# Third input buffer for the SSM block loop, with the block loads issued one block earlier

A Trainium2 kernel in raw Bass, reviewed for correctness before it was run.

## The reference

~~~python
import math
import jax, jax.numpy as jnp
from jax import lax
import numpy as np
D_MODEL = 1024
BATCH = 1
SEQ = 1024
DEPTH = 1
D_POOL = D_MODEL
POOL_WINDOWS = (2, 4, 8, 16)
POOL_GROUPS = len(POOL_WINDOWS)
POOL_GROUP_WIDTH = D_POOL // POOL_GROUPS
D_SSM = D_MODEL
SSM_GROUP = 16
SSM_GROUPS = D_SSM // SSM_GROUP
SSM_STATE = 64
DT_MIN = 1e-3
DT_MAX = 1e-1
RMS_EPS = 1e-6
IN_SPLITS = (D_POOL, 2 * D_POOL, 2 * D_POOL + D_SSM, 2 * D_POOL + 2 * D_SSM,
             2 * D_POOL + 2 * D_SSM + D_MODEL)
IN_COLS = 2 * D_POOL + 2 * D_SSM + 2 * D_MODEL
kernel_name = 'hybrid_pool_s5_gated_block'
def rmsnorm(x, gain):
    xf = x.astype(jnp.float32)
    y = xf * lax.rsqrt(jnp.mean(xf * xf, axis=-1, keepdims=True) + RMS_EPS)
    return (y * gain.astype(jnp.float32)).astype(x.dtype)
def causal_pool_mixer(u, pool_w, pool_scale):
    bsz, seq, _ = u.shape
    uf = u.astype(jnp.float32)
    csum = jnp.cumsum(uf, axis=1)
    pos = jnp.arange(1, seq + 1, dtype=jnp.float32)[None, :, None]
    pooled = []
    for g, w in enumerate(POOL_WINDOWS):
        cs = csum[..., g * POOL_GROUP_WIDTH:(g + 1) * POOL_GROUP_WIDTH]
        lagged = jnp.pad(cs, ((0, 0), (w, 0), (0, 0)))[:, :seq]
        count = jnp.minimum(pos, float(w))
        pooled.append((cs - lagged) / count)
    pooled = (jnp.concatenate(pooled, axis=-1) - uf).astype(u.dtype)
    pooled = pooled.reshape(bsz, seq, POOL_GROUPS, POOL_GROUP_WIDTH)
    mixed = jnp.einsum('blgc,gcd->blgd', pooled, pool_w).reshape(bsz, seq, D_POOL)
    return mixed * pool_scale
def _complex_linear_combine(e1, e2):
    ar1, ai1, br1, bi1 = e1
    ar2, ai2, br2, bi2 = e2
    ar = ar2 * ar1 - ai2 * ai1
    ai = ar2 * ai1 + ai2 * ar1
    br = ar2 * br1 - ai2 * bi1 + br2
    bi = ar2 * bi1 + ai2 * br1 + bi2
    return (ar, ai, br, bi)
def s5_mixer(u, a_re, a_im, log_dt, b_re, b_im, c_re, c_im, d_skip, glu_w, glu_b):
    bsz, seq, _ = u.shape
    uf = u.astype(jnp.float32).reshape(bsz, seq, SSM_GROUPS, SSM_GROUP)
    dt = jnp.exp(log_dt.astype(jnp.float32))[:, None]
    lam_re = jnp.minimum(a_re.astype(jnp.float32), -1e-4)
    lam_im = a_im.astype(jnp.float32)
    mag = jnp.exp(lam_re * dt)
    abar_re = mag * jnp.cos(lam_im * dt)
    abar_im = mag * jnp.sin(lam_im * dt)
    den = lam_re * lam_re + lam_im * lam_im
    num_re = abar_re - 1.0
    f_re = (num_re * lam_re + abar_im * lam_im) / den
    f_im = (abar_im * lam_re - num_re * lam_im) / den
    f_re, f_im = f_re[:, :, None], f_im[:, :, None]
    bb_re = f_re * b_re - f_im * b_im
    bb_im = f_re * b_im + f_im * b_re
    bu_re = jnp.einsum('blgh,gph->blgp', uf, bb_re)
    bu_im = jnp.einsum('blgh,gph->blgp', uf, bb_im)
    a_seq_re = jnp.broadcast_to(abar_re[None, None], (1, seq, SSM_GROUPS, SSM_STATE))
    a_seq_im = jnp.broadcast_to(abar_im[None, None], (1, seq, SSM_GROUPS, SSM_STATE))
    _, _, s_re, s_im = lax.associative_scan(
        _complex_linear_combine, (a_seq_re, a_seq_im, bu_re, bu_im), axis=1)
    y = (jnp.einsum('blgp,ghp->blgh', s_re, c_re)
         - jnp.einsum('blgp,ghp->blgh', s_im, c_im)
         + d_skip * uf)
    y = jax.nn.gelu(y.reshape(bsz, seq, D_SSM).astype(u.dtype))
    return y * jax.nn.sigmoid(y @ glu_w + glu_b)
def hybrid_layer(x, c, w_ada, b_ada, norm_pre, norm_post, w_in, pool_w, pool_scale,
                 a_re, a_im, log_dt, b_re, b_im, c_re, c_im, d_skip, glu_w, glu_b,
                 w_branch_pool, w_branch_ssm, w_out):
    mod = jax.nn.silu(c) @ w_ada + b_ada
    shift, scale, gate = jnp.split(mod, 3, axis=-1)
    h = rmsnorm(x, norm_pre) * (1.0 + scale[:, None, :]) + shift[:, None, :]
    proj = h @ w_in
    u_pool, z_pool, u_ssm, z_ssm, g_pool, g_ssm = jnp.split(proj, list(IN_SPLITS), axis=-1)
    y_pool = causal_pool_mixer(u_pool, pool_w, pool_scale) * jax.nn.silu(z_pool)
    y_ssm = s5_mixer(u_ssm, a_re, a_im, log_dt, b_re, b_im, c_re, c_im, d_skip,
                     glu_w, glu_b) * jax.nn.silu(z_ssm)
    merged = (jax.nn.sigmoid(g_pool) * (y_pool @ w_branch_pool)
              + jax.nn.sigmoid(g_ssm) * (y_ssm @ w_branch_ssm))
    out = merged @ w_out
    return x + gate[:, None, :] * rmsnorm(out, norm_post)
def setup_inputs(seed: int = 0) -> dict:
    key = jax.random.key(seed)
    ks = jax.random.split(key, 24)
    f32 = jnp.float32
    def nrm(k, shape, s):
        return jax.random.normal(k, shape, f32) * s
    G, P, H = SSM_GROUPS, SSM_STATE, SSM_GROUP
    n_idx = jnp.arange(P, dtype=f32)
    return {
        'x': nrm(ks[0], (BATCH, SEQ, D_MODEL), 1.0),
        'c': nrm(ks[1], (BATCH, D_MODEL), 1.0),
        'w_ada': nrm(ks[2], (DEPTH, D_MODEL, 3 * D_MODEL), 0.5 * D_MODEL ** -0.5),
        'b_ada': nrm(ks[3], (DEPTH, 3 * D_MODEL), 0.02),
        'norm_pre': 1.0 + nrm(ks[4], (DEPTH, D_MODEL), 0.02),
        'norm_post': 1.0 + nrm(ks[5], (DEPTH, D_MODEL), 0.02),
        'w_in': nrm(ks[6], (DEPTH, D_MODEL, IN_COLS), D_MODEL ** -0.5),
        'pool_w': nrm(ks[7], (DEPTH, POOL_GROUPS, POOL_GROUP_WIDTH, POOL_GROUP_WIDTH),
                      POOL_GROUP_WIDTH ** -0.5),
        'pool_scale': 1.0 + nrm(ks[8], (DEPTH, D_POOL), 0.02),
        'ssm_a_re': -0.5 + nrm(ks[9], (DEPTH, G, P), 0.01),
        'ssm_a_im': math.pi * n_idx + nrm(ks[10], (DEPTH, G, P), 0.01),
        'ssm_log_dt': jax.random.uniform(ks[11], (DEPTH, G), f32,
                                         math.log(DT_MIN), math.log(DT_MAX)),
        'ssm_b_re': nrm(ks[12], (DEPTH, G, P, H), (2 * H) ** -0.5),
        'ssm_b_im': nrm(ks[13], (DEPTH, G, P, H), (2 * H) ** -0.5),
        'ssm_c_re': nrm(ks[14], (DEPTH, G, H, P), P ** -0.5),
        'ssm_c_im': nrm(ks[15], (DEPTH, G, H, P), P ** -0.5),
        'ssm_d': nrm(ks[16], (DEPTH, G, H), 0.5),
        'glu_w': nrm(ks[17], (DEPTH, D_SSM, D_SSM), D_SSM ** -0.5),
        'glu_b': nrm(ks[18], (DEPTH, D_SSM), 0.02),
        'w_branch_pool': nrm(ks[19], (DEPTH, D_POOL, D_MODEL), D_POOL ** -0.5),
        'w_branch_ssm': nrm(ks[20], (DEPTH, D_SSM, D_MODEL), D_SSM ** -0.5),
        'w_out': nrm(ks[21], (DEPTH, D_MODEL, D_MODEL), D_MODEL ** -0.5),
    }
def reference(x, c, w_ada, b_ada, norm_pre, norm_post, w_in, pool_w, pool_scale,
              ssm_a_re, ssm_a_im, ssm_log_dt, ssm_b_re, ssm_b_im, ssm_c_re, ssm_c_im,
              ssm_d, glu_w, glu_b, w_branch_pool, w_branch_ssm, w_out):
    for layer in range(DEPTH):
        x = hybrid_layer(x, c, w_ada[layer], b_ada[layer], norm_pre[layer], norm_post[layer],
                         w_in[layer], pool_w[layer], pool_scale[layer],
                         ssm_a_re[layer], ssm_a_im[layer], ssm_log_dt[layer],
                         ssm_b_re[layer], ssm_b_im[layer], ssm_c_re[layer], ssm_c_im[layer],
                         ssm_d[layer], glu_w[layer], glu_b[layer],
                         w_branch_pool[layer], w_branch_ssm[layer], w_out[layer])
    return x
_drawn_inputs = setup_inputs
def setup_inputs(seed=0):
    import zlib
    import numpy as np
    out = dict(_drawn_inputs(seed))
    spreads = {}
    factors = {'norm_pre': 6.655,
     'norm_post': 22.46,
     'pool_scale': 25.821,
     'ssm_a_re': 64.0,
     'ssm_a_im': 43.256,
     'ssm_log_dt': 50.68,
     'ssm_b_re': 61.04,
     'ssm_b_im': 61.2,
     'ssm_c_re': 59.496,
     'ssm_c_im': 61.12,
     'glu_w': 6.216,
     'glu_b': 64.0}
    for name, (base, spread) in spreads.items():
        noise = np.random.default_rng([zlib.crc32(name.encode()), seed]).standard_normal(out[name].shape)
        drawn = base * np.exp(spread * noise) if base else spread * noise
        out[name] = __import__('jax').numpy.asarray(drawn.astype(out[name].dtype))
    for name, factor in factors.items():
        out[name] = (out[name] * factor).astype(out[name].dtype)
    return out
~~~

## The kernel before

This version passed the check below.

Parts that the change does not touch are left out, as marked.

~~~python
from contextlib import ExitStack
import concourse.bass as bass
from concourse import mybir
from concourse.alu_op_type import AluOpType as ALU
ACT = mybir.ActivationFunctionType
F32 = mybir.dt.float32
F32R = mybir.dt.float32r
I32 = mybir.dt.int32
P = 128
D = 1024
KT = D // P
SEQ = 1024
CH = 8
NC = SEQ // CH
HALF = 512
G = 64
SG = 16
NS = 64
GB = P // SG
WINDOWS = (2, 4, 8, 16)
LEVELS = 4
EPS = 1e-6
CF = 80
IO = 32
TILE = 4096
HOST = [("gs", n) for n in range(4)] + [("us", 0)]
# ... lines 27 to 34 left out
FIRST = [("gs", n) for n in range(KT)] + [("zs", 0)]
PAIRS = [("us", a) for a in range(0, KT, 2)] + [("gp", a) for a in range(0, KT, 2)] + [("zs", a) for a in (1, 3, 5)]
PAIRS += [("zp", 4), ("zp", 0), ("zp", 2)]
NP = len(PAIRS)
FILL = {0: [("zs", 7)], 4: [("zp", 6)], 7: [("zp", 7)]}
USES, JOBS = list(FIRST), list(FIRST)
# ... lines 41 to 52 left out
USE = {u: p for p, u in enumerate(USES)}
JOB = {u: j for j, u in enumerate(JOBS)}
X_TILES_ACT, X_TILES_DVE = ((0, 1, 3), (4, 6, 7)), ((2,), (5,))
XT_ORDER = (2, 0, 1, 3, 4, 5, 6, 7)
SLOT = [j if j < 3 else (j - 1) % 2 for j in range(len(JOBS))]
SPLIT = {u: s for s, u in enumerate([u for u in USES if u[0] != "ga"])}
P1, P2, P6, P5, P3, P4, P7 = range(7)
S_ORDER = []
# ... lines 61 to 63 left out
S_POS = {u: n for n, u in enumerate(S_ORDER)}
W_ORDER = [(0, i) for i in range(7)]
# ... lines 66 to 68 left out
W_POS = {u: n for n, u in enumerate(W_ORDER)}
RING = 8
def ring_slot(j, i):
    return (7 * j + i + 1) % RING
CHUNKS = [("cos", 0), ("sin", 0)]
# ... lines 74 to 89 left out
def half_pi_parts():
# ... lines 91 to 93 left out
    for bits in (10, 22, 34):
        n = rest // (unit << (34 - bits))
        parts.append(n / 2 ** bits)
        rest -= n * (unit << (34 - bits))
    return parts + [rest / (unit << 34)]
# ... lines 99 to 109 left out
def build(nc, x, c_d, cols_d, consts_d, a_re_d, a_im_d, log_dt_d, bc_d, w_ada_d, wstream_d, pool_d, w_out_d, out):
    ctx = ExitStack()
    with ctx:
        def sem(name):
            return ctx.enter_context(nc.semaphore(name))
        def psum(name):
            return ctx.enter_context(nc.psum_tensor(name, [P, 2 * HALF], F32))
        cur = [-(-nc.sbuf_base // 64) * 64]
        def at(name, shape, offset, dt=F32):
            return nc.alloc_sbuf_tensor_at(name, shape, dt, offset=offset)
# ... lines 120 to 124 left out
        def new(name, shape, dt=F32):
            t = at(name, shape, cur[0], dt)
            cur[0] += nbytes(shape)
            return t
        big = [P, KT, SEQ]
        b_shape = [P, 4, 2, 4, HALF]
        bop_at = cur[0]
        bop = new("bop", b_shape, F32R)
        ada = at("ada", b_shape, bop_at)
        raw_at = cur[0]
        raw = [new(f"raw{s}", [P, KT, P]) for s in range(2)]
        w_hi_at = cur[0]
        w_hi = [new(f"w_hi{s}", [P, KT, P], F32R) for s in range(2)]
        w_lo_at = cur[0]
        w_lo = [new(f"w_lo{s}", [P, KT, P], F32R) for s in range(2)]
        squares = at("squares", [P, SEQ], raw_at + 3 * TILE)
        gt_at = cur[0]
        gt = [new(f"gt{s}", [P, SEQ]) for s in range(2)]
        mod_out = at("mod_out", [P, 2, D], gt_at)
        rt_at = cur[0]
        rt = [new(f"rt{s}", [P, SEQ]) for s in range(2)]
        diag = at("diag", [P, CH, P], rt_at)
        a_at = cur[0]
        b_at, c_at = a_at + 8 * TILE, a_at + 16 * TILE
        cur[0] = a_at + 24 * TILE
        def hb(q, k):
            return bop[:, 2 * (k // 4):2 * (k // 4) + 2, q, k % 4, :]
# ... lines 152 to 186 left out
        win_new = at("win_new", [P, GB, P], p1[0])
        cos_p = ssm("cos_p", [P, GB, NC])
        wout_new = at("wout_new", [P, GB, CH, SG], p1[0])
        sin_p = ssm("sin_p", [P, GB, NC])
        assert p1[0] <= bop_at + 8 * TILE
        p1[0] = c_at + 6 * TILE
# ... lines 193 to 198 left out
        dk = ssm("dk", [P, GB, SG])
        assert p1[0] <= c_at + 8 * TILE
        b12 = at("b12", [P, 4, HALF], bop_at + 6 * TILE)
        p1[0] = c_at
        win = ssm("win", [P, GB, P])
        u_in = [ssm("u_in0", [P, GB, NC])]
        pool_hi = ssm("pool_hi", [P, 2, SEQ], F32R)
        pool_lo = ssm("pool_lo", [P, 2, SEQ], F32R)
        wout = ssm("wout", [P, GB, CH, SG])
        taps = ssm("taps", [P, GB, CH, SG])
        p1[0] = a_at
        u_in.append(ssm("u_in1", [P, GB, NC]))
        st = ssm("st", [P, GB, NC])
        sw = ssm("sw", [P, GB, NC])
        sq = ssm("sq", [P, GB, NC])
        y_act = ssm("y_act", [P, GB, NC])
        cos_t, sin_t = [], []
        for s in range(2):
            cos_t.append(ssm(f"cos_t{s}", [P, GB, NC]))
            sin_t.append(ssm(f"sin_t{s}", [P, GB, NC]))
        pad = [P, CH, 1 + NC]
        pu, pa, pb = ssm("pu", pad), ssm("pa", pad), ssm("pb", pad)
        cos_pa, sin_pa = ssm("cos_pa", [P, GB, NC]), ssm("sin_pa", [P, GB, NC])
        vta = ssm("vta", [P, GB, CH, SG])
        zp_t = [t[:, :] for t in (gt[1], rt[1], gt[0], rt[0])]
        zp_t += [t[:, :, :].rearrange("p g c -> p (g c)") for t in (cos_pa, sin_pa)]
        zp_t += [vta[:, :, :, :].rearrange("p g t h -> p (g t h)"), pu[:, :, :].rearrange("p t c -> p (t c)")[:, 0:SEQ]]
        zs_last = zp_t[6]
        pfix = ssm("pfix", [P, CH, 2])
        assert p1[0] <= c_at, p1[0]
        cols = new("cols", [P, 56])
        consts = new("consts", [P, 232])
        mod_acc = new("mod_acc", [P, 2 * KT])
        g_col = new("g_col", [P, KT])
        s_col = new("s_col", [P, KT])
        gate_col = new("gate_col", [P, KT])
        glub = new("glub", [P, KT])
        r8 = new("r8", [P, KT, GB])
        stat = new("stat", [P, 6, 8])
        eye_c = at("eye_c", [P, GB, P + SG], cur[0])
        pw_raw = new("pw_raw", [P, 4, P])
        gate_row = at("gate_row", [P, D], cur[0])
        silu_row = at("silu_row", [P, D], cur[0])
        zs_t = [at("zs_t", [P, SEQ], cur[0]), gt[1]]
        pw_hi = new("pw_hi", [P, 4, P], F32R)
        pw_lo = new("pw_lo", [P, 4, P], F32R)
        assert cur[0] <= nc.sbuf_usable_end, cur[0]
        npre, b_ada = cols[:, 0:8], cols[:, 8:32]
        npost, pscale, glu_b = cols[:, 32:40], cols[:, 40:48], cols[:, 48:56]
        ident = consts[:, 0:128]
        sign = consts[:, 128:129]
        inv_n = consts[:, 149:213].rearrange("p (g t c) -> p g t c", t=CH, c=2)
        dmask = consts[:, 213:229]
        psa = psum("psa")
        ps = [psum("ps0"), psum("ps1"), psa]
        psb = psum("psb")
        def bank_of(j, i):
            even = 1 - j % 2
            if i in (P5, P3):
                return (ps[0] if even else ps[1])[:, HALF * even:HALF * even + HALF]
            if i == P2:
                return ps[1][:, HALF:D] if j else psb[:, 0:HALF]
            return ps[0][:, 0:HALF] if even else psb[:, HALF:D]
        turned = [(psa, HALF * (g // 3) + (P + SG) * (g % 3)) for g in range(6)] + [(psb, (P + SG) * g) for g in range(2)]
        xt = [ps[0], ps[1], psb, psa, psb, psa, psb, psb]
        def scratch(name, shape):
            return nc.dram_tensor(name, shape, F32).ap()
        coef_d = scratch("coef_d", [KT, P, GB * CF])
        b12_d = scratch("b12_d", [4, P, HALF])
        win_d = scratch("win_d", [KT, P, SEQ])
        wout_d = scratch("wout_d", [KT, P, SEQ])
        cos_d = scratch("cos_d", [KT // 2, P, SEQ])
        sin_d = scratch("sin_d", [KT // 2, P, SEQ])
        k_d = scratch("k_d", [KT, SG, GB, CH, SG])
        u_d = scratch("u_d", [KT, P, SEQ])
        y_d = scratch("y_d", [KT, P, SEQ])
        m1_d = scratch("m1_d", [KT, P, SEQ])
        gs_d = scratch("gs_d", [KT, P, SEQ])
        gp_d = scratch("gp_d", [KT, P, SEQ])
        zs_d = scratch("zs_d", [KT, P, SEQ])
        gate_d = scratch("gate_d", [D])
        zp_d = scratch("zp_d", [KT, P, SEQ])
        pair_d = {"us": u_d, "gp": gp_d, "zs": zs_d, "zp": zp_d}
        def two(name):
            return [sem(name + "0"), sem(name + "1")]
# ... lines 284 to 312 left out
        cos_ready, sin_ready, cos_stored, sin_stored = (sem("cos_ready"), sem("sin_ready"), sem("cos_stored"),
                                                        sem("sin_stored"))
        win_in, wout_in, taps_in, tables_in, u_loaded = (sem("win_in"), sem("wout_in"), sem("taps_in"),
                                                         two("tables_in"), two("u_loaded"))
        pads_ready, taps_zero = sem("pads_ready"), sem("taps_zero")
        x_done, swapped, x_taken = sem("x_done"), sem("swapped"), sem("x_taken")
# ... lines 319 to 352 left out
        MAGIC = 12582912.0
# ... lines 354 to 430 left out
        def reduced_angles(steps):
            do, stt = steps.do, nc.vector.scalar_tensor_tensor
            k, r, q = (wide[m] for m in ("k", "r", "q"))
            src = wide["ang"]
            for scale in (2048.0, 1.0):
                rounded(steps, k, src, 1.0 / (1.5707963267948966 * scale))
                for part in half_pi_parts():
                    do(stt(r, k, -part * scale, src, ALU.mult, ALU.add))
                    src = r
            rounded(steps, q, k, 0.25)
            do(stt(q, q, -4.0, k, ALU.mult, ALU.add))
# ... lines 442 to 503 left out
        def powers(steps, *spans):
            do, tt, ts, cmul, square = s5_steps(nc.vector, steps)
            pr, pi = pw_re, pw_im
            def power(dst, src, by, n):
                wideb = lambda a: a[:, :, by:by + 1].broadcast_to((P, G, n))
                cmul(pr[:, :, dst:dst + n], pi[:, :, dst:dst + n], pr[:, :, src:src + n], pi[:, :, src:src + n],
                     wideb(pr), wideb(pi), tmp_a[:, :, 0:n], tmp_b[:, :, 0:n])
            for span in spans:
# ... lines 512 to 540 left out
        def _(sp):
# ... lines 542 to 631 left out
                sp.wait_ge(c21_done, j + 1)
                if kind == "us":
                    sp.wait_ge(c11_done, j + 1)
                    sp.wait_ge(c22_done, j + 1)
                    sp.wait_ge(c12_done, j + 1)
                else:
                    sp.wait_ge(func_done, 2 * (j - 3))
                sp.dma_start(pair_d[kind][a], gt[1 - j % 2][:, :]).then_inc(pair_stored[j % 2], 16)
                sp.dma_start(pair_d[kind][a + 1], rt[1 - j % 2][:, :]).then_inc(pair_stored[j % 2], 16)
            load_pair(1)
            sp.wait_ge(coef_stored, 16)
            load_cf(0)
            load_cfp(0)
            store_gs(7)
            sp.wait_ge(job_out[slot(("zs", 0))], evicted(("zs", 0)))
            sp.dma_start(zs_d[0], gt[0][:, :]).then_inc(zs_stored, 16)
            for j in range(NP):
                if (j - 1, "b") in CHUNK_AT:
                    made(CHUNK_AT[j - 1, "b"])
                if (j, "a") in CHUNK_AT:
                    made(CHUNK_AT[j, "a"])
                if j + 2 < NP:
                    load_pair(j + 2)
                if j == NP - 1:
                    pair_read(NP - 2)
                    sp.wait_ge(win_stored, 16 * KT)
                    sp.wait_ge(wout_stored, 16 * KT)
                    sp.wait_ge(cos_stored, 16 * (KT // 2))
                    sp.wait_ge(sin_stored, 16 * (KT // 2))
                    sp.wait_ge(a_done, KT)
                    for k in range(4):
                        sp.dma_start(b12[:, k, :], b12_d[k]).then_inc(b12_in, 16)
                    for p in (len(FIRST), len(FIRST) + 1):
                        sp.dma_start(raw[p % 2][:, :, :], wstream_d[HOST.index(USES[p])]).then_inc(raw_in[p % 2], 16)
                if 0 < j < NP - 1:
                    store_pair(j - 1)
                made_taps(CHUNK_AT.get((j, "a")))
            def load_win(b):
                sp.dma_start(win[:, :, :].rearrange("p g q -> p (g q)"), win_d[b]).then_inc(win_in, 16)
            def load_u(b):
                src = u_d[b].rearrange("(g h) (t c) -> t h g c", h=SG, t=CH)
                for t in range(CH):
                    sp.dma_start(u_in[b % 2][SG * t:SG * t + SG, :, :], src[t]).then_inc(u_loaded[b % 2], 16)
            def load_wout(b):
                sp.dma_start(wout[:, :, :, :].rearrange("p g t h -> p (g t h)"), wout_d[b]).then_inc(wout_in, 16)
            def load_taps(b):
                for t in range(CH):
                    sp.dma_start(taps[SG * t:SG * t + SG, :, 0:CH - t, :], k_d[b][:, :, t:CH, :]).then_inc(taps_in, 16)
            def load_tables(b):
                src = slice(NS * (b % 2), NS * (b % 2) + NS)
                for dst, table in ((cos_t[b % 2], cos_d[b // 2]), (sin_t[b % 2], sin_d[b // 2])):
                    for r in range(2):
                        sp.dma_start(dst[NS * r:NS * r + NS, :, :].rearrange("p g c -> p (g c)"), table[src]).then_inc(tables_in[b % 2], 16)
            def load_pw(i):
                sp.dma_start(pw_raw[:, :, :], pool_d[i]).then_inc(pw_in, 16)
            load_wout(0)
            pair_read(NP - 1)
            for s in range(2):
                sp.wait_ge(pair_stored[s], 32 * 2)
            load_win(0)
            load_u(0)
            sp.wait_ge(st_done, len(S_ORDER))
            load_tables(0)
            load_w(USE["up", 0] + 2)
            load_w(USE["up", 0] + 3)
            load_pw(0)
            sp.wait_ge(taps_zero, 1)
            load_taps(0)
            load_u(1)
            load_tables(1)
            for m in range(KT):
                i, last = m // 2, m == KT - 1
                sp.wait_ge(x_done, m + 1)
                if not last:
                    load_win(m + 1)
                if m:
                    sp.wait_ge(y_done, m)
                    if not last:
                        load_u(m + 1)
                    load_wout(m)
                    load_taps(m)
                load_w(USE["up", m] + 4)
                if m == 2:
                    sp.wait_ge(pair_stored[(NP - 3) % 2], 32 * ((NP - 1) // 2))
                    for n in (4, 5):
                        sp.dma_start(zp_t[n], zp_d[n]).then_inc(zp_in, 16)
                if m == 1:
                    sp.wait_ge(job_out[slot(("zs", 7))], evicted(("zs", 7)))
                    sp.dma_start(zs_d[7], zs_last).then_inc(zs_stored, 16)
                if m + 2 < KT:
                    sp.wait_ge(cos_stored, 16 * (m // 2 + 2))
                    sp.wait_ge(sin_stored, 16 * (m // 2 + 2))
                    sp.wait_ge(sq_ready, m + 1)
                    load_tables(m + 2)
                if m % 2 and not last:
                    sp.wait_ge(pw_ready, i + 1)
                    load_pw(i + 1)
                for u in FILL.get(m, ()):
                    if u != ("zp", 7):
                        load_w(USE[u] + 4)
            sp.wait_ge(mm_done, JOB["pp", 7] + 1)
            def load_gp(n):
                sp.dma_start(gt[0][:, :], gp_d[n]).then_inc(gp_in, 16)
            def load_zs(n):
                if n >= 2:
                    sp.wait_ge(yz_done, n - 1)
                sp.dma_start(zs_t[n % 2][:, :], zs_d[n]).then_inc(zs_in[n % 2], 16)
            def load_y(w):
                sp.wait_ge(y_stored, 16 * CH * (2 * w + 2))
                for n in (2 * w, 2 * w + 1):
                    sp.dma_start(y_raw[:, n, :], y_d[n]).then_inc(y_loaded[w], 16)
            p = USE["bp", 0]
            for s in range(2):
                sp.wait_ge(pair_stored[s], 32 * ((NP - 1 - s) // 2))
            sp.wait_ge(job_out[slot(("pp", 7))], evicted(("pp", 7)))
            sp.wait_ge(in_lo_done, 3)
            load_gp(0)
            sp.dma_start(silu_row[:, :], c_d).then_inc(c_in, 16)
            load_w(p + 3)
            sp.wait_ge(in_lo_done, KT)
            sp.wait_ge(zs_stored, 32)
            sp.wait_ge(sq_ready, KT)
            load_y(0)
            for n in range(KT):
# ... lines 756 to 780 left out
            sp.wait_ge(gate_ready, 1)
            sp.dma_start(gate_d.rearrange("(k p) -> p k", p=P), gate_col[:, :], allow_slow_non_contiguous=True).then_inc(gate_stored, 16)
            for n in range(KT):
                if n == 1:
# ... lines 785 to 807 left out
        def _(act):
            fn = nc.scalar.activation
            def split_hi(p):
                act.wait_ge(raw_in[p % 2], 16 * (p // 2) + 16)
                if p != 2 and previous(p) is not None:
                    act.wait_ge(mm_done, previous(p) + 1)
                fn((wx_hi if p == 2 else w_hi[p % 2])[:, :, :], raw[p % 2][:, :, :], ACT.Copy).then_inc(hi_done, 1)
# ... lines 815 to 834 left out
            def h_of(k):
                if k < 2:
                    act.wait_ge(xt_done, XT_ORDER.index(k) + 1)
                    src = xt[k]
                else:
                    act.wait_ge(xt_taken, k - 1)
                    src = h_full[k]
                act.wait_ge(mod_ready, 2 * k + 2)
                fn(h_full[k][:, :], src[:, :], ACT.Identity, bias=s_col[:, k:k + 1],
                   scale=g_col[:, k:k + 1]).then_inc(h_ready, 1)
            def h_high(k):
# ... lines 846 to 866 left out
            def evac(u, dst, func, **kw):
                act.wait_ge(mm_done, JOB[u] + 1)
                src = ps[slot(u)][:, :]
                if len(dst.shape) == 3:
                    src = src.rearrange("p (t c) -> p t c", c=NC)
                fn(dst, src, func, **kw).then_inc(job_out[slot(u)], 1)
            def t_high(k):
                act.wait_ge(b12_stored, 16 * 4)
# ... lines 875 to 893 left out
            def pair_high(j, i):
# ... lines 895 to 906 left out
                u = pair_weights(j)
                src = {P1: u[:, 0, 0:4, :], P2: u[:, 0, 4:8, :], P4: u[:, 1, 4:8, :]}.get(i)
                if src is None:
                    src = r_f[o // 4][:, o % 4, :].rearrange("p (k m) -> p k m", m=P)
                fn(r_hi[o // 4][:, o % 4, :].rearrange("p (k m) -> p k m", m=P), src, ACT.Copy).then_inc(pair_hi, 1)
            def copy_p1(j):
                act.wait_ge(pair_stored[j % 2], 32 * (j // 2))
# ... lines 914 to 944 left out
            def prep_out(chunk):
# ... lines 946 to 950 left out
                act.wait_ge(win_stored, 16 * b)
                six = psa[:, :].rearrange("p (a n) -> p a n", a=2)[:, :, 0:3 * (P + SG)].rearrange("p a (g n) -> p a g n", g=3)
                two_ = psb[:, 0:2 * (P + SG)].rearrange("p (g n) -> p g n", g=2)
                fn(win_new[:, 0:6, :].rearrange("p (a g) q -> p a g q", a=2), six[:, :, :, 0:P], ACT.Copy)
                fn(win_new[:, 6:GB, :], two_[:, :, 0:P], ACT.Copy).then_inc(win_ready, 1)
# ... lines 956 to 968 left out
            for j in range(NP):
# ... lines 970 to 981 left out
                if j:
                    c21(j - 1)
                    pair_high(j, P7)
                    pair_high(j, P4)
                if not more:
                    act.wait_ge(b12_in, 16 * 4)
                    fn(bop[:, 1, 0, :, :], b12[:, :, :], ACT.Copy).then_inc(b12_hi, 1)
# ... lines 989 to 991 left out
                prep_out(CHUNK_AT.get((j, "a")))
                if not more:
                    act.wait_ge(st_done, S_POS[j, P5] + 1)
                    split_hi(USE["up", 0])
# ... lines 996 to 1002 left out
            def swap_x(m):
                act.wait_ge(x_done, m + 1)
                act.wait_ge(sq_ready, m)
                sw2 = sw[:, :, :].rearrange("p g c -> p (g c)")
                fn(sw2[0:NS, :], psa[NS:P, :], ACT.Copy)
                fn(sw2[NS:P, :], psa[0:NS, :], ACT.Copy, scale=-1.0).then_inc(swapped, 1)
            def swap_z(m):
                act.wait_ge(z_ready, m + 1)
                fn(sw[0:NS, :, :], st[NS:P, :, :], ACT.Copy)
                fn(sw[NS:P, :, :], st[0:NS, :, :], ACT.Copy, scale=-1.0).then_inc(swapped, 1)
            def y_out(m):
                act.wait_ge(y_done, m + 1)
                act.wait_ge(y_stored, 16 * CH * m)
                fn(y_act[:, :, :].rearrange("p g c -> p (g c)"), psb[:, :], ACT.Gelu_apprx_tanh).then_inc(y_taken, 1)
            def store_y(m):
                act.wait_ge(y_taken, m + 1)
# ... lines 1019 to 1021 left out
            def pool_high(m):
                i = m // 2
                act.wait_ge(pooled, m + 1)
                if i and m % 2 == 0:
                    act.wait_ge(mm_done, JOB["pp", m - 1] + 1)
                fn(pool_hi[:, m % 2, :].rearrange("p (t c) -> p t c", c=NC), (pb if i % 2 == 0 else pa)[:, :, 1:],
                   ACT.Copy).then_inc(pool_hi_done, 1)
            def in_high(n):
# ... lines 1030 to 1077 left out
            act.wait_ge(y_taken, KT)
            fn(psb[:, :], silu_row[:, :], ACT.Silu).then_inc(silu_ready, 1)
            for i, u in enumerate(following):
                if i:
# ... lines 1082 to 1133 left out
        def _(dve):
# ... lines 1135 to 1383 left out
            dve.wait_ge(k_stored, 16 * CH * KT)
            nc.vector.memset(taps[:, :, :, :], 0.0).then_inc(taps_zero, 1)
            dve.wait_ge(st_done, len(S_ORDER))
            nc.vector.memset(sq[:, :, 0:1], 0.0).then_inc(pads_ready, 1)
# ... lines 1388 to 1391 left out
            def rotate_in(m):
                dve.wait_ge(tables_in[m % 2], 64 * (m // 2) + 64)
                dve.wait_ge(swapped, 2 * m + 1)
                did(tt(flat(sw), flat(sw), flat(sin_t[m % 2]), ALU.mult))
                tt(flat(st), psa[:, :], flat(cos_t[m % 2]), ALU.mult).then_inc(x_taken, 1)
                dve.wait_ge(x_taken, m + 1)
                steps.landed()
                do(tt(flat(st), flat(st), flat(sw), ALU.add))
            def scans(m):
                for g in range(GB):
                    ins = nc.vector.tensor_tensor_scan(st[:, g, :], r8[:, m, g:g + 1].broadcast_to((P, NC)),
                                                       st[:, g, :], 0.0, ALU.mult, ALU.add)
                    if g < GB - 1:
                        did(ins)
                ins.then_inc(z_ready, 1)
            def rotate_out(m):
# ... lines 1408 to 1412 left out
                steps.landed()
                tt(sq[:, :, 1:NC], st[:, :, 0:NC - 1], sw[:, :, 0:NC - 1], ALU.subtract).then_inc(sq_ready, 1)
            def pooled_in(m):
                return pb if m // 2 % 2 == 0 else pa
            def pooling(m):
# ... lines 1418 to 1422 left out
                for l in range(i + 1):
                    d = 1 << l
                    if d < CH:
                        did(tt(o[:, d:, 1:], s[:, d:, 1:], s[:, 0:CH - d, 1:], ALU.add))
                    do(tt(o[:, 0:d, 1:], s[:, 0:d, 1:], s[:, CH - d:, 0:NC], ALU.add))
                    s, o = o, (pb if o is pa else pa)
                did(stt(o[:, :, 1:], s[:, :, 1:], 1.0 / WINDOWS[i], pu[:, :, 1:], ALU.mult, ALU.subtract))
# ... lines 1430 to 1432 left out
            def pool_low(m):
                dve.wait_ge(pool_hi_done, m + 1)
                tt(pool_lo[:, m % 2, :].rearrange("p (t c) -> p t c", c=NC), pooled_in(m)[:, :, 1:],
                   pool_hi[:, m % 2, :].bitcast(F32).rearrange("p (t c) -> p t c", c=NC),
                   ALU.subtract).then_inc(pool_lo_done, 1)
            def yp_out(n):
# ... lines 1439 to 1487 left out
            def gate_sum(n):
                p = USE["ga", n]
                dve.wait_ge(raw_in[p % 2], 16 * (p // 2) + 16)
                if n:
                    dve.wait_ge(gate_taken, n)
                stt(psa[:, :], raw[p % 2][:, :, :].rearrange("p k m -> p (k m)"), 1.0, psb[:, :], ALU.mult, ALU.mult,
                    accum_out=mod_acc[:, n % 2:n % 2 + 1]).then_inc(raw_free[p % 2], 1)
                dve.wait_ge(raw_free[p % 2], p // 2 + 1)
# ... lines 1496 to 1533 left out
            def merge(n):
                q, last = n % 2, n == KT - 1
                if last:
                    for t in range(4):
                        wo_low(t)
# ... lines 1539 to 1543 left out
                tt(rt[q][:, :], gt[q][:, :], rt[q][:, :], ALU.add).then_inc(m_sum, 1)
                if last:
                    wo_low(4)
                dve.wait_ge(m_hi_done, n + 1)
# ... lines 1548 to 1555 left out
            for t in range(CH):
                one = slice(t, t + 1)
                last = t == CH - 1
                u = ("out", t)
                bank, g, r = ps[slot(u)], gt[t % 2], rt[t % 2]
                if t >= 2:
                    dve.wait_ge(out_stored[t % 2], 16 * (t // 2))
                if not last:
                    dve.wait_ge(o_sums, t + 1)
                    ts(stat[:, 1, one], stat[:, 0, one], 0.25 / D, EPS, ALU.mult, ALU.add).then_inc(o_var, 1)
# ... lines 1566 to 1583 left out
        def _(pe):
            mm = nc.tensor.matmul
            h = tuple(lambda k, f, q=q: bop[:, 2 * (k // 4) + f, q, k % 4, :] for q in range(2))
            def plain(hi, lo):
                return tuple(lambda k, f, x=x: x[:, k, f * HALF:f * HALF + HALF] for x in (hi, lo))
            def k_step(u, k, x_hi, x_lo, order=range(KT)):
                p = USE[u]
                hi, lo = (wx_hi, wx_lo) if p == 2 else (w_hi[p % 2], w_lo[p % 2])
                for q, (a, b) in enumerate(((hi, x_hi), (hi, x_lo), (lo, x_hi))):
                    for f in range(2):
                        last = mm(ps[slot(u)][:, f * HALF:f * HALF + HALF], a[:, k, :], b(k, f),
                                  start=k == order[0] and q == 0, stop=k == order[-1] and q == 2)
                return last
            def begin(u):
                pe.wait_ge(raw_free[USE[u] % 2], USE[u] // 2 + 1)
                if evicted(u) > 1:
                    pe.wait_ge(job_out[slot(u)], evicted(u) - 1)
            def product(u, xs, split=None, between=None):
                begin(u)
                for k in range(KT):
                    if between is not None and k == 6:
                        between()
                    if split is not None:
                        pe.wait_ge(in_lo_done, split + k + 1)
                    last = k_step(u, k, *xs)
                last.then_inc(mm_done, 1)
            def transposed(k, tiles):
                if k >= 4:
                    pe.wait_ge(xt_taken, 5 if k == 7 else k - 3)
                for t in tiles:
                    if k == XT_ORDER[0]:
                        pe.wait_ge(x_scaled, t + 1)
                    last = mm(xt[k][:, t * P:t * P + P], x_tok[:, t, k * P:k * P + P], diag[:, t, :],
                              start=True, stop=True)
                if CH - 1 in tiles:
                    last.then_inc(xt_done, 1)
            def step(n, k):
                u = ("gs", n)
# ... lines 1622 to 1627 left out
                pe.wait_ge(h_done, k + 1)
                last = k_step(u, k, *h)
                if k == KT - 1:
                    last.then_inc(mm_done, 1)
            for tiles in (range(0, 4), range(4, CH)):
                for k in XT_ORDER[:4]:
# ... lines 1634 to 1648 left out
            def part_a(chunk):
# ... lines 1650 to 1657 left out
                for g in range(GB):
                    vg = v[:, g, :, :].rearrange("p j h -> p (j h)")
                    bank, at_ = turned[g]
                    last = mm(bank[:, at_:at_ + P + SG], vg, eye_c[:, g, :], start=True, stop=True)
                last.then_inc(a_done, 1)
            def half_product(j, i):
                o = ring_slot(j, i)
# ... lines 1665 to 1691 left out
                for k in range(4):
                    if wide_b is None:
                        n = {P5: 0, P6: 1, P7: 2, P4: 3}[i]
                        b_hi, b_lo = t_hi[:, k, n, :], t_lo[:, k, n, :]
                    else:
                        b_hi, b_lo = (bop[:, wide_b, q, k, :] for q in range(2))
                    w = slice(k * P, k * P + P)
                    a_hi, a_lo = r_hi[o // 4][:, o % 4, w], r_lo[o // 4][:, o % 4, w]
                    for q, (a, b) in enumerate(((a_hi, b_hi), (a_hi, b_lo), (a_lo, b_hi))):
                        last = mm(bank, a, b, start=k == 0 and q == 0 and not adds, stop=k == 3 and q == 2,
                                  skip_group_check=adds)
                last.then_inc(st_done, 1)
            for j in range(NP):
                half_product(j, P1)
                half_product(j, P2)
                if j == 0:
                    pe.wait_ge(t_done, 4)
                part_a(CHUNK_AT.get((j - 1, "b")))
                if j:
                    half_product(j - 1, P4)
                    half_product(j - 1, P3)
                part_a(CHUNK_AT.get((j, "a")))
                half_product(j, P6)
                half_product(j, P5)
                half_product(j, P7)
            turn0, order0 = ("up", 0), (4, 5, 6, 7, 0, 1, 2, 3)
            begin(turn0)
            pe.wait_ge(c21_done, NP - 1)
            pe.wait_ge(c12_done, NP - 1)
            for k in order0[:2]:
                k_step(turn0, k, *h, order0)
            half_product(NP - 1, P4)
            half_product(NP - 1, P3)
            for k in order0[2:]:
                if k == 0:
                    pe.wait_ge(b12_lo, 1)
                last = k_step(turn0, k, *h, order0)
            last.then_inc(mm_done, 1)
            def part_b(m):
                pe.wait_ge(win_in, 16 * m + 16)
                pe.wait_ge(u_loaded[m % 2], 16 * CH * (m // 2) + 16 * CH)
                pe.wait_ge(x_taken, m)
                for g in range(GB):
                    last = mm(psa[:, g * P:g * P + P], win[:, g, :], u_in[m % 2][:, g, :], start=True, stop=True)
                last.then_inc(x_done, 1)
            def part_c(m):
                pe.wait_ge(sq_ready, m + 1)
                pe.wait_ge(wout_in, 16 * m + 16)
                pe.wait_ge(taps_in, 16 * CH * m + 16 * CH)
                pe.wait_ge(y_taken, m)
                if m == 0:
                    pe.wait_ge(c21_done, NP)
                for g in range(GB):
                    mm(psb[:, g * P:g * P + P], taps[:, g, :, :].rearrange("p r h -> p (r h)"), u_in[m % 2][:, g, :],
                       start=True, stop=False)
                    last = mm(psb[:, g * P:g * P + P], wout[:, g, :, :].rearrange("p r h -> p (r h)"), sq[:, g, :],
                              start=False, stop=True)
                last.then_inc(y_done, 1)
            def pool_product(n):
                u = ("pp", n)
                q = n % 2
                pe.wait_ge(job_out[slot(u)], evicted(u) - 1)
                for k in range(2):
                    for p, (a, b) in enumerate(((pw_hi, pool_hi), (pw_hi, pool_lo), (pw_lo, pool_hi))):
                        for f in range(2):
                            last = mm(ps[slot(u)][:, f * HALF:f * HALF + HALF], a[:, 2 * q + k, :],
                                      b[:, k, f * HALF:f * HALF + HALF],
                                      start=k == 0 and p == 0, stop=k == 1 and p == 2)
                last.then_inc(mm_done, 1)
            def pool_pair_ready(i):
                pe.wait_ge(pw_ready, i + 1)
                pe.wait_ge(pool_lo_done, 2 * i + 2)
            pe.wait_ge(k_taken, KT)
            for m in range(KT):
                even = m % 2 == 0
                if m:
                    product(("up", m), h)
                part_b(m)
                if even and m:
                    pool_pair_ready(m // 2 - 1)
                    pool_product(m - 2)
                    pool_product(m - 1)
                if m and m < KT - 1:
                    part_c(m - 1)
                if m == 0:
                    pe.wait_ge(c11_done, NP)
                    pe.wait_ge(c12_done, NP)
                for u in FILL.get(m, ()):
                    product(u, h)
            part_c(KT - 2)
            pool_pair_ready(3)
            pool_product(6)
            pool_product(7)
            for n in range(KT):
                product(("bp", n), h, 0 if n == 0 else None, between=(lambda: part_c(KT - 1)) if n == 1 else None)
            y = plain(y_hi, y_lo)
# ... lines 1788 to 1791 left out
            def out_tile(t, k, f, first, final):
                for q, (a, b) in enumerate(((m_hi, wo_hi[k]), (m_hi, wo_lo[:, k, :]), (m_lo, wo_hi[k]))):
                    ins = mm(ps[slot(("out", t))][:, f * HALF:f * HALF + HALF], a[:, k, t * P:t * P + P],
                             b[:, f * HALF:f * HALF + HALF], start=first and q == 0, stop=final and q == 2)
                return ins
# ... lines 1797 to 1811 left out
def kernel(x, c, w_ada, b_ada, norm_pre, norm_post, w_in, pool_w, pool_scale,
# ... lines 1813 to 1822 left out
    ada = np.asarray(w_ada[0]).T.reshape(3 * KT, P, D)
    win = tiles(w_in[0])
    u_pool, z_pool, u_ssm, z_ssm, g_pool, g_ssm = (win[KT * q:KT * q + KT] for q in range(6))
    pw = np.asarray(pool_w[0])
    pool = pw.reshape(4, 2, P, 2, P).transpose(0, 2, 3, 1, 4).reshape(4, P, 4, P)
# ... lines 1828 to 1869 left out
    args = [nc.dram_tensor(k, a.shape, mybir.dt.from_np(a.dtype), kind="ExternalInput").ap()
            for k, a in arrays.items()]
    args.append(nc.dram_tensor("out", (1, SEQ, D), F32, kind="ExternalOutput").ap())
# ... lines 1873 to 1876 left out
~~~

## The change

The SSM loop reads each block's inputs from `u_in`, which had two buffers, so block m+1 could be fetched only after block m-1 had been fully consumed. The change adds a third buffer, `u_in2`, in the area shared by `gate_row`, `silu_row` and `zs_t`, and rotates the buffers with `b % 3`. Block 2 is then fetched before the loop and block m+2 inside trip m. The load gains a block of lead, and `load_wout` and `load_taps` go ahead of it on the queue.

~~~diff
--- before.py
+++ after.py
@@ -237,8 +237,9 @@
         stat = new("stat", [P, 6, 8])
         eye_c = at("eye_c", [P, GB, P + SG], cur[0])
         pw_raw = new("pw_raw", [P, 4, P])
         gate_row = at("gate_row", [P, D], cur[0])
+        u_in.append(at("u_in2", [P, GB, NC], cur[0]))
         silu_row = at("silu_row", [P, D], cur[0])
         zs_t = [at("zs_t", [P, SEQ], cur[0]), gt[1]]
         pw_hi = new("pw_hi", [P, 4, P], F32R)
         pw_lo = new("pw_lo", [P, 4, P], F32R)
@@ -670,9 +671,9 @@
                 sp.dma_start(win[:, :, :].rearrange("p g q -> p (g q)"), win_d[b]).then_inc(win_in, 16)
             def load_u(b):
                 src = u_d[b].rearrange("(g h) (t c) -> t h g c", h=SG, t=CH)
                 for t in range(CH):
-                    sp.dma_start(u_in[b % 2][SG * t:SG * t + SG, :, :], src[t]).then_inc(u_loaded[b % 2], 16)
+                    sp.dma_start(u_in[b % 3][SG * t:SG * t + SG, :, :], src[t]).then_inc(u_loaded[b % 2], 16)
             def load_wout(b):
                 sp.dma_start(wout[:, :, :, :].rearrange("p g t h -> p (g t h)"), wout_d[b]).then_inc(wout_in, 16)
             def load_taps(b):
                 for t in range(CH):
@@ -698,19 +699,20 @@
             sp.wait_ge(taps_zero, 1)
             load_taps(0)
             load_u(1)
             load_tables(1)
+            load_u(2)
             for m in range(KT):
                 i, last = m // 2, m == KT - 1
                 sp.wait_ge(x_done, m + 1)
                 if not last:
                     load_win(m + 1)
                 if m:
                     sp.wait_ge(y_done, m)
-                    if not last:
-                        load_u(m + 1)
                     load_wout(m)
                     load_taps(m)
+                    if m + 2 < KT:
+                        load_u(m + 2)
                 load_w(USE["up", m] + 4)
                 if m == 2:
                     sp.wait_ge(pair_stored[(NP - 3) % 2], 32 * ((NP - 1) // 2))
                     for n in (4, 5):
@@ -1731,9 +1733,9 @@
                 pe.wait_ge(win_in, 16 * m + 16)
                 pe.wait_ge(u_loaded[m % 2], 16 * CH * (m // 2) + 16 * CH)
                 pe.wait_ge(x_taken, m)
                 for g in range(GB):
-                    last = mm(psa[:, g * P:g * P + P], win[:, g, :], u_in[m % 2][:, g, :], start=True, stop=True)
+                    last = mm(psa[:, g * P:g * P + P], win[:, g, :], u_in[m % 3][:, g, :], start=True, stop=True)
                 last.then_inc(x_done, 1)
             def part_c(m):
                 pe.wait_ge(sq_ready, m + 1)
                 pe.wait_ge(wout_in, 16 * m + 16)
@@ -1741,9 +1743,9 @@
                 pe.wait_ge(y_taken, m)
                 if m == 0:
                     pe.wait_ge(c21_done, NP)
                 for g in range(GB):
-                    mm(psb[:, g * P:g * P + P], taps[:, g, :, :].rearrange("p r h -> p (r h)"), u_in[m % 2][:, g, :],
+                    mm(psb[:, g * P:g * P + P], taps[:, g, :, :].rearrange("p r h -> p (r h)"), u_in[m % 3][:, g, :],
                        start=True, stop=False)
                     last = mm(psb[:, g * P:g * P + P], wout[:, g, :, :].rearrange("p r h -> p (r h)"), sq[:, g, :],
                               start=False, stop=True)
                 last.then_inc(y_done, 1)
~~~

## The check

The check is the build for the chip, then a run in the instruction-level simulator with its race detector on. The run must end, and the outputs must be finite and agree with the reference within bounds. The ways it can end:

A. it passes
B. a data race: two accesses to the same memory (SBUF, PSUM or DRAM) that nothing orders, a PSUM bank conflict among them
C. a semaphore race: a wait that different increments can meet, or an increment or clear that is not ordered with a wait and can change what the wait sees
D. deadlock or hang: instructions wait on each other for ever, whether the build finds the cycle, the simulator stops, or the run times out
E. NaN or inf turns up in an output or on the way
F. wrong values: finite, but they differ from the reference by more than the check allows
G. a read of memory that was never written or still holds another tile's data, or an access out of bounds
H. the build refuses the kernel: no space, an operand or instruction that the hardware rules do not allow, or a check of the builder such as low-precision accumulation
I. the chip stops the program with an error

## The review, before the run

**Semaphore `u_loaded` (least trusted).** The buffers now rotate by three, but the semaphores still rotate by two: `.then_inc(u_loaded[b % 2], 16)`.

- Each `load_u` is eight DMAs of +16, so 128 per block. `load_u(0)` and `load_u(2)` both count on `u_loaded[0]`.
- `part_b(0)` waits for `16 * CH * 0 + 16 * CH` = 128, and `part_b(2)` for 256.
- Between `load_u(0)` and the new `load_u(2)`, SP waits on `st_done` and `taps_zero`, plus whatever `load_w` contains. No visible line waits on `u_loaded[0]` or `x_done`.
- Sixteen DMAs can therefore be in flight on one semaphore, and the 128 can be met by a mixture, for example six of block 0 and two of block 2.
- The Trainium skill's page "DMA: Bandwidth & Descriptors" says that completion is not FIFO per issuing engine and that each in-flight slot needs its own semaphore. Issue order on SP therefore does not close this.

Before the change, `load_u(2)` followed `y_done >= 1`, which put it after `part_b(0)`. That order is gone.

**Loads inside the loop.** `load_u(m + 2)` runs for m = 1 to 5, after `x_done >= m+1` and `y_done >= m`. `part_b(m)` has then consumed `load_u(m)`, the previous user of the same semaphore. Only the load before the loop is loose.

**Rotation of the three buffers.** `load_u(m + 2)` overwrites the buffer of block m-1, and `y_done >= m` proves `part_c(m - 1)` has finished. Blocks 3 to 7 load in trips 1 to 5, so each block loads exactly once. The final totals are 512 on each semaphore, as the waits need.

**Memory of `u_in2`.** It is placed at `cur[0]` just after `pw_raw`, and `cur[0]` does not advance.

- It holds 8 × 128 × 4 = 4096 bytes per partition. `pw_hi` and `pw_lo` are then allocated from the same address at 2048 bytes each, so the overlap is exact.
- `gate_row`, `silu_row` and `zs_t` can use that area because their visible uses lie outside the pool products. `u_in2` is live during them.
- It holds block 2 from before the loop until `part_c(2)` in PE trip 3, and block 5 until `part_c(5)` in trip 6.
- PE trip 2 runs `part_b(2)`, which reads `u_in2`, and then `pool_product(0)` and `pool_product(1)`, which read `pw_hi` and `pw_lo`.
- The split that raises `pw_ready` is out of view. SP does not wait for `pw_ready` before `load_u(2)`, and PE waits for it only after `part_b(2)`.
- The load and the split are therefore two unordered writes of the same bytes. Even a lucky order loses one operand. This is a second, independent fault.

**Which shows first.** The load of block 2 follows `load_pw(0)`, eight tap DMAs, eight `load_u(1)` DMAs and four table DMAs. Meanwhile PE still has six k-steps of `up 0` to run before the 128 wait. Later pool splits must follow the earlier pool products, so the split probably sits after `swap_x` in the ACT loop. If so, PE has passed the 128 wait before `pw_hi` is written, and the `u_loaded[0]` conflict probably shows first. That placement is inferred; an earlier split would bring the memory race first.

**Checked and found safe.**
- `eye_c` also covers this area, but SP waits `a_done >= KT` before the load.
- `pair_stored >= 64` on both semaphores precedes every `u_d` read.
- `load_wout` and `load_taps` keep their `y_done` guard.
- List order gives `u_in[2]` the new buffer; shape and dtype match the other two.
- Space does not grow, and aliasing through `at` is already usual here.
- No wait lost its increment, so a deadlock is unlikely.
- The numerics are unchanged apart from the clobbering, which would give wrong values if no detector stopped the run.

Chances: A 2%, B 41%, C 49%, D 1%, E 1%, F 4%, G 1%, H 1%, I 0%.

Forecast: C.

## The result

The version failed with a data race.

~~~text
RaceCondition: Single-core race (core 0)
WRITE(u_in2_144) without proper synchronization with prior op WRITE(pw_hi_147) which is Activation instruction #273, but this WRITE is only synchronized with Activation instructions through #265. The current op is SDMA packets on HWDGE queue of SP (qSPDynamicHW) engines 0,1,2,3,4,5,6,7,8,9,10,11,12,13,14,15 (#260 on engine 0).
Prior Instruction I-1796 : ACT Activation wait:S[pw_in]>=16 out=[dt.float32r@pw_hi_147_set:[[512, 128], [1, 512]]] in=[dt.float32@pw_raw_142_set:[[512, 128], [1, 512]], 0, 1, 0] func=ActivationFunctionType.Copy  update:S[pw_hi_done]++1
Current Instruction I-570 :  SP DMACopy out=[dt.float32@u_in2_144_set:[[1024, 16], [128, 8], [1, 128]]] in=[dt.float32@u_d_set+262144:[[1024, 16], [16384, 8], [1, 128]]] queue=qSPDynamicHW mode=Copy oob_is_err=True cce_op=AluOpType.bypass single_packet=False ant_dge_precooked=True  update:S[u_loaded0]+=16
~~~

## The repair

A later version passed the same check. Against the failing version:

~~~diff
--- before.py
+++ after.py
@@ -139,20 +139,20 @@
         w_lo = [new(f"w_lo{s}", [P, KT, P], F32R) for s in range(2)]
         squares = at("squares", [P, SEQ], raw_at + 3 * TILE)
         gt_at = cur[0]
         gt = [new(f"gt{s}", [P, SEQ]) for s in range(2)]
         mod_out = at("mod_out", [P, 2, D], gt_at)
         rt_at = cur[0]
         rt = [new(f"rt{s}", [P, SEQ]) for s in range(2)]
         diag = at("diag", [P, CH, P], rt_at)
         a_at = cur[0]
-        b_at, c_at = a_at + 8 * TILE, a_at + 16 * TILE
-        cur[0] = a_at + 24 * TILE
+        b_at, c_at = a_at + 8 * TILE, a_at + 16 * TILE + 96
+        cur[0] = c_at + 8 * TILE
         def hb(q, k):
             return bop[:, 2 * (k // 4):2 * (k // 4) + 2, q, k % 4, :]
         def halves(ap):
             return ap.rearrange("p (f m) -> p f m", f=2)
         h_full = [at(f"h_full{k}", [P, SEQ], a_at + (2 * (k % 4) + k // 4) * TILE) for k in range(KT)]
         t_hi = at("t_hi", [P, 4, 4, HALF], a_at, F32R)
         t_lo = at("t_lo", [P, 4, 4, HALF], b_at, F32R)
         t_f = at("t_f", [P, 4, 4, HALF], b_at)
         x_tok = at("x_tok", big, b_at)
@@ -201,61 +201,60 @@
         b12 = at("b12", [P, 4, HALF], bop_at + 6 * TILE)
         p1[0] = c_at
         win = ssm("win", [P, GB, P])
         u_in = [ssm("u_in0", [P, GB, NC])]
         pool_hi = ssm("pool_hi", [P, 2, SEQ], F32R)
         pool_lo = ssm("pool_lo", [P, 2, SEQ], F32R)
         wout = ssm("wout", [P, GB, CH, SG])
         taps = ssm("taps", [P, GB, CH, SG])
         p1[0] = a_at
-        u_in.append(ssm("u_in1", [P, GB, NC]))
+        u_in += [ssm("u_in1", [P, GB, NC]), ssm("u_in2", [P, GB, NC])]
         st = ssm("st", [P, GB, NC])
         sw = ssm("sw", [P, GB, NC])
         sq = ssm("sq", [P, GB, NC])
         y_act = ssm("y_act", [P, GB, NC])
         cos_t, sin_t = [], []
         for s in range(2):
             cos_t.append(ssm(f"cos_t{s}", [P, GB, NC]))
             sin_t.append(ssm(f"sin_t{s}", [P, GB, NC]))
         pad = [P, CH, 1 + NC]
         pu, pa, pb = ssm("pu", pad), ssm("pa", pad), ssm("pb", pad)
         cos_pa, sin_pa = ssm("cos_pa", [P, GB, NC]), ssm("sin_pa", [P, GB, NC])
         vta = ssm("vta", [P, GB, CH, SG])
         zp_t = [t[:, :] for t in (gt[1], rt[1], gt[0], rt[0])]
         zp_t += [t[:, :, :].rearrange("p g c -> p (g c)") for t in (cos_pa, sin_pa)]
         zp_t += [vta[:, :, :, :].rearrange("p g t h -> p (g t h)"), pu[:, :, :].rearrange("p t c -> p (t c)")[:, 0:SEQ]]
         zs_last = zp_t[6]
-        pfix = ssm("pfix", [P, CH, 2])
         assert p1[0] <= c_at, p1[0]
         cols = new("cols", [P, 56])
         consts = new("consts", [P, 232])
         mod_acc = new("mod_acc", [P, 2 * KT])
         g_col = new("g_col", [P, KT])
         s_col = new("s_col", [P, KT])
         gate_col = new("gate_col", [P, KT])
         glub = new("glub", [P, KT])
         r8 = new("r8", [P, KT, GB])
         stat = new("stat", [P, 6, 8])
         eye_c = at("eye_c", [P, GB, P + SG], cur[0])
         pw_raw = new("pw_raw", [P, 4, P])
         gate_row = at("gate_row", [P, D], cur[0])
-        u_in.append(at("u_in2", [P, GB, NC], cur[0]))
         silu_row = at("silu_row", [P, D], cur[0])
         zs_t = [at("zs_t", [P, SEQ], cur[0]), gt[1]]
         pw_hi = new("pw_hi", [P, 4, P], F32R)
         pw_lo = new("pw_lo", [P, 4, P], F32R)
         assert cur[0] <= nc.sbuf_usable_end, cur[0]
         npre, b_ada = cols[:, 0:8], cols[:, 8:32]
         npost, pscale, glu_b = cols[:, 32:40], cols[:, 40:48], cols[:, 48:56]
         ident = consts[:, 0:128]
         sign = consts[:, 128:129]
         inv_n = consts[:, 149:213].rearrange("p (g t c) -> p g t c", t=CH, c=2)
         dmask = consts[:, 213:229]
+        pfix = consts[:, 129:145].rearrange("p (t c) -> p t c", c=2)
         psa = psum("psa")
         ps = [psum("ps0"), psum("ps1"), psa]
         psb = psum("psb")
         def bank_of(j, i):
             even = 1 - j % 2
             if i in (P5, P3):
                 return (ps[0] if even else ps[1])[:, HALF * even:HALF * even + HALF]
             if i == P2:
                 return ps[1][:, HALF:D] if j else psb[:, 0:HALF]
@@ -308,19 +307,19 @@
         c11_done, c12_done, c21_done, c22_done = sem("c11_done"), sem("c12_done"), sem("c21_done"), sem("c22_done")
         pair_stored = two("pair_stored")
         v_ready, eye_ready, a_done, win_ready, win_stored = (sem("v_ready"), sem("eye_ready"), sem("a_done"),
                                                           sem("win_ready"), sem("win_stored"))
         k_taken, k_ready, k_stored = sem("k_taken"), sem("k_ready"), sem("k_stored")
         wout_ready, wout_stored = sem("wout_ready"), sem("wout_stored")
         cos_ready, sin_ready, cos_stored, sin_stored = (sem("cos_ready"), sem("sin_ready"), sem("cos_stored"),
                                                         sem("sin_stored"))
         win_in, wout_in, taps_in, tables_in, u_loaded = (sem("win_in"), sem("wout_in"), sem("taps_in"),
-                                                         two("tables_in"), two("u_loaded"))
+                                                         two("tables_in"), [sem(f"u_loaded{q}") for q in range(3)])
         pads_ready, taps_zero = sem("pads_ready"), sem("taps_zero")
         x_done, swapped, x_taken = sem("x_done"), sem("swapped"), sem("x_taken")
         z_ready, z_used, sq_ready = sem("z_ready"), sem("z_used"), sem("sq_ready")
         y_done, y_taken, y_stored = sem("y_done"), sem("y_taken"), sem("y_stored")
         pw_in, pw_hi_done, pw_ready = sem("pw_in"), sem("pw_hi_done"), sem("pw_ready")
         pooled, pool_hi_done, pool_lo_done = sem("pooled"), sem("pool_hi_done"), sem("pool_lo_done")
         gs_stored = two("gs_stored")
         zs_stored = sem("zs_stored")
         y_loaded = [sem(f"y_loaded{w}") for w in range(4)]
@@ -666,19 +665,19 @@
                         sp.dma_start(raw[p % 2][:, :, :], wstream_d[HOST.index(USES[p])]).then_inc(raw_in[p % 2], 16)
                 if 0 < j < NP - 1:
                     store_pair(j - 1)
                 made_taps(CHUNK_AT.get((j, "a")))
             def load_win(b):
                 sp.dma_start(win[:, :, :].rearrange("p g q -> p (g q)"), win_d[b]).then_inc(win_in, 16)
             def load_u(b):
                 src = u_d[b].rearrange("(g h) (t c) -> t h g c", h=SG, t=CH)
                 for t in range(CH):
-                    sp.dma_start(u_in[b % 3][SG * t:SG * t + SG, :, :], src[t]).then_inc(u_loaded[b % 2], 16)
+                    sp.dma_start(u_in[b % 3][SG * t:SG * t + SG, :, :], src[t]).then_inc(u_loaded[b % 3], 16)
             def load_wout(b):
                 sp.dma_start(wout[:, :, :, :].rearrange("p g t h -> p (g t h)"), wout_d[b]).then_inc(wout_in, 16)
             def load_taps(b):
                 for t in range(CH):
                     sp.dma_start(taps[SG * t:SG * t + SG, :, 0:CH - t, :], k_d[b][:, :, t:CH, :]).then_inc(taps_in, 16)
             def load_tables(b):
                 src = slice(NS * (b % 2), NS * (b % 2) + NS)
                 for dst, table in ((cos_t[b % 2], cos_d[b // 2]), (sin_t[b % 2], sin_d[b // 2])):
                     for r in range(2):
@@ -1725,19 +1724,19 @@
             half_product(NP - 1, P4)
             half_product(NP - 1, P3)
             for k in order0[2:]:
                 if k == 0:
                     pe.wait_ge(b12_lo, 1)
                 last = k_step(turn0, k, *h, order0)
             last.then_inc(mm_done, 1)
             def part_b(m):
                 pe.wait_ge(win_in, 16 * m + 16)
-                pe.wait_ge(u_loaded[m % 2], 16 * CH * (m // 2) + 16 * CH)
+                pe.wait_ge(u_loaded[m % 3], 16 * CH * (m // 3) + 16 * CH)
                 pe.wait_ge(x_taken, m)
                 for g in range(GB):
                     last = mm(psa[:, g * P:g * P + P], win[:, g, :], u_in[m % 3][:, g, :], start=True, stop=True)
                 last.then_inc(x_done, 1)
             def part_c(m):
                 pe.wait_ge(sq_ready, m + 1)
                 pe.wait_ge(wout_in, 16 * m + 16)
                 pe.wait_ge(taps_in, 16 * CH * m + 16 * CH)
                 pe.wait_ge(y_taken, m)
~~~

## Which parts matter

Each of these was run through the same check:

- only the part of the repair at lines 210 to 210 (from `u_in.append(ssm("u_in1", [P, GB, NC]))`) of the failing version: was refused by the build ("AssertionError: 188704 /   line 1875, in kernel: build(nc, *args) /   line 228, in build: assert p1[0] <= c_at, p1[0]")
- only the part of the repair at lines 675 to 1734 (from `sp.dma_start(u_in[b % 3][SG * t:SG * t + SG, :, :], src[t]).then_inc(u`) of the failing version: was refused by the build ("IndexError: list index out of range /   line 1875, in kernel: build(nc, *args) /   line 541, in build: @block.sync")
- the repair without its part at lines 148 to 149 (from `b_at, c_at = a_at + 8 * TILE, a_at + 16 * TILE`) of the failing version: was refused by the build ("AssertionError: 188640 /   line 1874, in kernel: build(nc, *args) /   line 227, in build: assert p1[0] <= c_at, p1[0]")
- the repair without its part at lines 210 to 210 (from `u_in.append(ssm("u_in1", [P, GB, NC]))`) of the failing version: was refused by the build ("IndexError: list index out of range /   line 1874, in kernel: build(nc, *args) /   line 540, in build: @block.sync")
- the repair without its part at lines 227 to 241 (from `pfix = ssm("pfix", [P, CH, 2])`) of the failing version: was refused by the build ("AssertionError: 188704 /   line 1876, in kernel: build(nc, *args) /   line 228, in build: assert p1[0] <= c_at, p1[0]")
- the repair without its part at lines 317 to 317 (from `two("tables_in"), two("u_loaded"))`) of the failing version: was refused by the build ("IndexError: list index out of range /   line 1874, in kernel: build(nc, *args) /   line 540, in build: @block.sync")

## Why

**The fault.** `u_in.append(at("u_in2", [P, GB, NC], cur[0]))` places the third input buffer at `cur[0]` without advancing it. `u_in2` takes 8 × 128 × 4 = 4096 bytes per partition. `pw_hi` and `pw_lo`, allocated next from the same address, take 4 × 128 × 4 = 2048 bytes each. The new buffer therefore covers both exactly.

**How the message comes about.** The failing DMA reads `u_d_set+262144`. One block of `u_d` is 128 × 1024 = 131072 elements, so this is block 2 with t = 0: the first DMA of the new `load_u(2)`.

The prior write is an ACT copy from `pw_raw` into `pw_hi` that waits for `S[pw_in]>=16`. Each `load_pw` adds 16 once, so this wait matches `load_pw(0)`. On SP, `load_pw(0)` comes before `load_taps(0)` (8 DMAs), `load_u(1)` (8), `load_tables(1)` (4) and then `load_u(2)`. No visible SP wait between them concerns this copy. The copy is Activation instruction #273, and SP's waits cover only #265.

**A wait would not cure it.** Block 2 is read by `part_b(2)` in PE trip 2 and by `part_c(2)` in trip 3. `pool_product(0)` and `pool_product(1)`, which read `pw_hi` and `pw_lo`, stand between them in trip 2. Both contents must be live at once, so ordering the two writes would only silence this pair and still lose one operand.

**The repair.** The cure is to give `u_in2` memory of its own.
- It moves to `u_in += [ssm("u_in1", ...), ssm("u_in2", ...)]`, and the old append goes.
- That region then holds thirteen 4096-byte tiles and three pads of 4128 bytes: 16 × TILE + 96. This explains the 96 added to `c_at`.
- `pfix` (64 bytes) moves into `consts[:, 129:145]`; 188704 − 188640 = 64.

The runs show that these space changes are needed for this placement to build. Adding only the new allocation fails the assertion at 188704. Leaving out the `c_at` part fails at 188640. Leaving out the `pfix` part fails at 188704 again.

The rest of the repair gives `u_loaded` three semaphores, indexed `% 3`, with waits of 128 × (m // 3) + 128. It has nothing to do with the reported overlap. It removes a second hazard, in which blocks 0 and 2 both counted on `u_loaded[0]`, so the wait for 128 could be met by a mixture.

**Not settled.** Every partial repair that was run was refused by the build, so no run shows the buffer move with the old semaphores, or the reverse. Whether the check would have reported the `u_loaded` hazard is not run. The exact place of the split in the ACT program is in lines left out, as is any other use of columns 129 to 144 of `consts`.

## On a chip

Yes. By the code, the DMA and the ACT copy write the same SBUF bytes while both contents are still needed, so at least part of the pool weights or of block 2's inputs would be lost and the results would be wrong, whichever write lands last. The Trainium skill's page "Trainium Architecture — The Big Picture" calls unsynchronised concurrent access to the same memory a real hazard; no chip run is shown.

## The review in hindsight

The review found the cause and chose another letter. It gave the exact overlap with `pw_hi` and `pw_lo`, the missing order ("two unordered writes of the same bytes") and the overlapping lifetimes, but called this "a second, independent fault" and forecast C.

One step that lacked support is "Later pool splits must follow the earlier pool products, so the split probably sits after `swap_x` in the ACT loop." A limit on later splits was applied to the first one, which has no earlier product to follow. The true position is in lines left out, and the review did mark its placement as inferred.

Two visible things spoke for `pw_hi` being written before `load_u(2)`. Twenty DMAs are issued between `load_pw(0)` and `load_u(2)`. PE's `pool_pair_ready(0)` waits for `pw_ready` to reach 1 before the first pool product, so the first group is prepared without waiting for any pool product.

The two faults also differed in how surely they give wrong data. The overlap loses data in every order, while the semaphore mixture gives wrong data only if `part_b(0)` is still waiting when block 2's increments arrive.

## What to carry to other kernels

When a buffer is added at an address other tiles already use, list every tile in that byte range and compare lifetimes trip by trip. If both contents must be live at once, no wait can cure it and the buffer needs its own space. When a rotation grows from two to three, grow its semaphores with it and recompute its wait counts: the Trainium skill's page "DMA: Bandwidth & Descriptors" asks for one semaphore per in-flight slot. When two faults are found, the one that does harm in every order is the graver; which of them the check reports first is a separate question.
